# Hybrid RG-LRU and HGRN2 layer with squared-ReLU MLP in two passes

A Trainium2 kernel in raw Bass, and a series of changes to it. Each change is traced through the code, then its result is given.

The kernel runs one layer over two token passes (`TH` = 1024 and 1072 columns), streaming 96 weight blocks through two slots. In pass 0 sync loads a block into `w_st`, the scalar engine rounds it into `w_hi` and raises `w_split`, gpsimd subtracts to get `w_lo` and raises `w_ready`, and sync stores both halves so that pass 1 can reload them. The tensor engine multiplies block by block into four `bank` tensors, and between half units it runs pieces of the per-head attention and recurrence into four `aux` banks. `number_aux` gives every use of an `aux` bank a number in schedule order. `aux_done` counts fills, `aux_free` counts emptyings of each bank, and `open_bank` waits for the use four numbers back before it fills a bank again.

## The inputs

The reference program's inputs, by name, type and shape:

~~~text
x_prompt: float32 [1, 2048, 1024]
x_sample: float32 [8, 4, 1024]
state_rglru_h: float32 [1, 8, 512]
state_rglru_conv: float32 [1, 8, 3, 512]
state_hgrn2: float32 [1, 8, 4, 128, 128]
meta_tokens: float32 [16, 1024]
ln_mix: float32 [1, 1024]
w_in: float32 [1, 1024, 3072]
conv_w: float32 [1, 4, 512]
conv_b: float32 [1, 512]
w_rg_a: float32 [1, 8, 64, 64]
b_rg_a: float32 [1, 8, 64]
w_rg_x: float32 [1, 8, 64, 64]
b_rg_x: float32 [1, 8, 64]
rg_lambda: float32 [1, 512]
hgrn_lb: float32 [1, 512]
hgrn_norm: float32 [1, 128]
w_out: float32 [1, 1024, 1024]
ln_mlp: float32 [1, 1024]
w_up: float32 [1, 1024, 4096]
w_down: float32 [1, 4096, 1024]
ln_final: float32 [1024]
~~~

## The kernel

This version passes the check below. Parts that the changes do not touch are left out, as marked.

~~~python
from contextlib import ExitStack
import numpy as np
import concourse.bass as bass
from concourse import mybir
F32 = mybir.dt.float32
F32R = mybir.dt.float32r
I32 = mybir.dt.int32
ALU = mybir.AluOpType
ACT = mybir.ActivationFunctionType
P = 128
DM = 1024
KB = DM // P
META, SEQ = 16, 2048
NSEQ, SLEN = 8, 4
NSMP = NSEQ * SLEN
HEADS = 4
CH = 128
LEVELS = 7
TAPS = 4
FF_GROUPS = 4
EPS = 1e-6
F_MIN = 1e-30
QSCALE = float(P) ** -0.5
TH = [1024, META + SEQ - 1024 + NSMP]
NP = [1024, META + SEQ - 1024]
TAIL = NP[1] - 1024
T8 = TAIL + NSMP
TMAX = TH[1]
TILES = [[(0, 512), (512, 512)], [(0, 358), (358, 358), (716, 356)]]
NT = [2, 3]
NCH = 8
BLOCKS = 96
V, G, XA, F, Q = range(5)
GA0, OUT0, MLP0 = 20, 24, 32
OUT_ORDER = [0, 1, 2, 4, 5, 6, 7, 3]
PC = {}
# ... lines 37 to 41 left out
NPARAM = _at
def unit_no(p, blk, t):
    return p * BLOCKS * NT[0] + blk * NT[p] + t
def tile_no(p, t, b):
    return KB * (NT[0] * p + t) + b + 1
def final_no(p, m, t):
    return KB * NT[0] * p + m * NT[p] + t + 1
def sum_no(p, m, t):
    return (KB - 1) * NT[0] * p + (m - 1) * NT[p] + t + 1
def post_no(p, kind, i, t):
    base = p * 16 * NT[0]
    return base + (i * 3 + kind) * NT[p] + t if kind < 3 else base + (12 + i) * NT[p] + t
RG_STEPS = [
# ... lines 55 to 58 left out
def rg_at(p, i, name):
    return p * 4 * len(RG_STEPS[0]) + i * len(RG_STEPS[p]) + RG_STEPS[p].index(name) + 1
S_STEPS = [["s0", "s1", "s2", "s3", "s5", "s6", "s7"],
           ["vm", "s0", "s1", "s2", "s3", "s5", "s6", "s7", "smul"]]
def s_at(p, i, name):
    return p * 4 * len(S_STEPS[0]) + i * len(S_STEPS[p]) + S_STEPS[p].index(name) + 1
O_STEPS = 4
PREP_STEPS = 25
PIECES = ["VT", "D"] + [f"L{l}" for l in range(1, 8)] + ["KT", "U", "O", "SS", "S1", "S2", "S3"]
SLOTS = [dict(zip(range(16), PIECES)),
         dict(zip([0, 4, 5, 6, 8, 9, 10, 12, 13, 14, 15, 16, 18, 19, 21, 22], PIECES))]
GATE_SLOT = [16, 24]
SQUARES_AFTER = {1: [0], 2: [1], 3: [2], 4: [3], 5: [4, 5], 6: [6, 7]}
RS_SLOT = [7, 1]
FINAL_SLOTS = {3: ("NF", 0), 4: ("FN", 0), 5: ("FN", 1), **{8 + b: ("FY", b) for b in range(8)}}
def schedule(p):
    out = []
    for i in range(HEADS + 1):
        blks = [5 * i + b for b in range(5)] if i < HEADS else [GA0 + c for c in range(4)]
        s = 0
        for blk in blks:
            for t in range(NT[p]):
                for half in range(2):
                    pieces = []
                    if p and i == 0 and s in FINAL_SLOTS:
                        pieces.append(FINAL_SLOTS[s])
                    if i == 0 and s == RS_SLOT[p]:
                        pieces.append(("RS", 0))
                    if i >= 1 and s in SLOTS[p]:
                        pieces.append((SLOTS[p][s], i - 1))
                    if i < HEADS and s == GATE_SLOT[p]:
                        pieces.append(("GATE", i))
                    out.append((i, blk, t, half, pieces))
                    s += 1
    return out
def aux_uses(p, name):
    if name in ("FN", "FY", "S1", "S2", "S3"):
        return 0
    if name in ("RS", "N2", "NF"):
        return NT[p]
    if name == "GATE":
        return 2 * NT[p]
    if name[0] == "L":
        return 1 + (p == 1 and int(name[1]) <= 4)
    if name == "U":
        return 2 + 3 * p
    return 2 + p
def number_aux():
    at, n, seen = {}, 0, []
    for p in range(2):
        order = [(name, i) for *_, pieces in schedule(p) for name, i in pieces] + [("N2", 0)] + [("NF", 0)] * p
        for name, i in order:
            own = p
            if name == "NF":
                own = len(seen)
                seen.append(name)
            at[(own, name, i)] = n
            n += aux_uses(own, name)
    return at
AUX = number_aux()
def build(nc, ins, outs):
    (xT, wall, par_d, wra_d, wrx_d, h0_d, cs_d, ss_d, ident_d, mask_d, smask_d) = ins
    (y_d, hp_d, cp_d, sp_d, hs_d, csn_d, ssn_d) = outs
    kept_hi = nc.dram_tensor("kept_hi", [BLOCKS, P, DM], F32, kind="Internal").ap()
    kept_lo = nc.dram_tensor("kept_lo", [BLOCKS, P, DM], F32, kind="Internal").ap()
    with ExitStack() as ctx:
        def sb(name, shape, dt=F32, stack=ctx):
            return stack.enter_context(nc.sbuf_tensor(name, shape, dt))
        def sem(name):
            return ctx.enter_context(nc.semaphore(name))
        a_hi = sb("a_hi", [P, KB, TMAX], F32R)
        a_lo = sb("a_lo", [P, KB, TMAX], F32R)
        xy = sb("xy", [P, KB, TMAX])
        w_st = sb("w_st", [P, 2, DM])
        w_hi = sb("w_hi", [P, 2, DM], F32R)
        w_lo = sb("w_lo", [P, 2, DM], F32R)
        rs = sb("rs", [P, TMAX])
        tmp = sb("tmp", [P, 2, 512])
        state = sb("state", [P, HEADS, P])
        ident = sb("ident", [P, P])
        ones = sb("ones", [P, P])
        par = sb("par", [P, NPARAM])
        eps = sb("eps", [P, 1])
        sp = sb("sp", [P, 4, 4])
        lbv = sb("lbv", [P, 2, 4])
        hprev = sb("hprev", [P, 4])
        xhist = sb("xhist", [P, 4, TAPS - 1])
        w_ra = sb("w_ra", [P, 4, P])
        w_rx = sb("w_rx", [P, 4, P])
        with ExitStack() as r:
            q = sb("q", [P, TMAX], stack=r)
            k = sb("k", [P, TMAX], stack=r)
            f = sb("f", [P, TMAX], stack=r)
            v = sb("v", [P, TMAX], stack=r)
            gate = sb("gate", [P, 2, TMAX], stack=r)
            with ExitStack() as r2:
                xs = sb("xs", [P, KB, TMAX], stack=r2)
            v_tok = sb("v_tok", [P, 9, P], stack=r)
            k_tok = sb("k_tok", [P, 9, P], stack=r)
            attn = sb("attn", [P, TMAX], stack=r)
            s_in = sb("s_in", [P, 9, P], stack=r)
            s_smp = sb("s_smp", [P, NSEQ, P], stack=r)
            xpad = sb("xpad", [P, TAPS - 1 + NP[1]], stack=r)
            xc = sb("xc", [P, TMAX], stack=r)
            ta = sb("ta", [P, TMAX], stack=r)
            ea = sb("ea", [P, TMAX], stack=r)
            spad = sb("spad", [P, 4, NSEQ, TAPS - 1 + SLEN], stack=r)
            h0 = sb("h0", [P, 4, NSEQ], stack=r)
            hout = sb("hout", [P, 4, NSEQ], stack=r)
            ncs = sb("ncs", [P, 4, NSEQ, TAPS - 1], stack=r)
            fold = sb("fold", [P, NSEQ], stack=r)
            mask = sb("mask", [P, P + LEVELS * 64], I32, stack=r)
            smask = sb("smask", [T8, NSEQ], stack=r)
        b_hi = sb("b_hi", [P, KB, TMAX], F32R)
        b_lo = sb("b_lo", [P, KB, TMAX], F32R)
        ig = k_tok[:, :, :].rearrange("p c d -> p (c d)")
        ge = xc
        sq = [q, k]
        rf = gate[:, 1, :]
        bank = [ctx.enter_context(nc.psum_tensor(f"bank{j}", [P, 512], F32)) for j in range(4)]
        aux = [ctx.enter_context(nc.psum_tensor(f"aux{j}", [P, 512], F32)) for j in range(4)]
        w_in = [sem("w_in0"), sem("w_in1")]
        w_split = sem("w_split")
        w_ready = sem("w_ready")
        w_kept = [sem("w_kept0"), sem("w_kept1")]
        w_again = [sem("w_again0"), sem("w_again1")]
        unit_done = sem("unit_done")
        bank_free = [sem(f"bank_free{j}") for j in range(4)]
        aux_done = sem("aux_done")
        aux_free = [sem(f"aux_free{j}") for j in range(4)]
        const_in = sem("const_in")
        par_in = sem("par_in")
        smp_in = sem("smp_in")
        consts = sem("consts")
        prep_act = sem("prep_act")
# ... lines 194 to 226 left out
        def evacuated(eng, u):
            eng.wait_ge(bank_free[u % 4], u // 4 + 1)
        def filled(eng, a):
            eng.wait_ge(aux_done, a + 1)
        def drained(eng, a):
            eng.wait_ge(aux_free[a % 4], a // 4 + 1)
        def col(name, j=0):
            return par[:, PC[name] + j:PC[name] + j + 1]
        def norms_before(p, which):
            return 2 * NT[0] * p + which * NT[p]
        def chunk_sets(p):
            return [(0, 4), (4, 4)] + ([(8, 1)] if p else [])
        def span(c, n=1):
            return (CH * c, CH * c + (CH * n if c < NCH else T8))
        def rows(c):
            return CH if c < NCH else T8
        block = ctx.enter_context(nc.Block())
        @block.sync
        def _(sync):
            def load(m, slot):
                sync.dma_start(w_st[:, slot, :], wall[m]).then_inc(w_in[slot], 16)
            def keep(m, slot):
                sync.dma_start(kept_hi[m], w_hi[:, slot, :].bitcast(F32)).then_inc(w_kept[slot], 16)
                sync.dma_start(kept_lo[m], w_lo[:, slot, :].bitcast(F32)).then_inc(w_kept[slot], 16)
            for j in range(2):
                load(j, j)
            with sync.Fori(0, BLOCKS // 2 - 1) as i:
                for j in range(2):
                    sync.wait_ge(w_ready, 2 * i + (j + 1))
                    load(2 * i + (2 + j), j)
                    keep(2 * i + j, j)
            for j in range(2):
                sync.wait_ge(w_ready, BLOCKS - 1 + j)
                keep(BLOCKS - 2 + j, j)
        @block.gpsimd
        def _(pool):
            pool.memset(ones[:, :], 1.0).then_inc(consts, 1)
            pool.memset(eps[:, :], EPS).then_inc(consts, 1)
            pool.memset(hprev[:, :], 0.0).then_inc(consts, 1)
            pool.memset(xhist[:, :, :], 0.0).then_inc(consts, 1)
            pool.memset(state[:, :, :], 0.0).then_inc(consts, 1)
            def split(slot, n):
                pool.wait_ge(w_split, n + 1)
                pool.tensor_tensor(w_lo[:, slot, :], w_st[:, slot, :], w_hi[:, slot, :].bitcast(F32),
                                   ALU.subtract).then_inc(w_ready, 1)
            pool.wait_ge(consts, 1)
            for j in range(2):
                split(j, j)
            with pool.Fori(1, BLOCKS // 2) as i:
                for j in range(2):
                    pool.wait_ge(w_kept[j], 32 * i)
                    pool.wait_ge(unit_done, 2 * NT[0] * i + unit_no(0, j - 1, 0))
                    split(j, 2 * i + j)
            def reload(m, slot):
                pool.dma_start(w_hi[:, slot, :], kept_hi[m]).then_inc(w_again[slot], 16)
                pool.dma_start(w_lo[:, slot, :], kept_lo[m]).then_inc(w_again[slot], 16)
            for j in range(2):
                pool.wait_ge(w_kept[j], 32 * (BLOCKS // 2))
                pool.wait_ge(unit_done, unit_no(0, BLOCKS + j - 1, 0))
                reload(j, j)
            with pool.Fori(1, BLOCKS // 2) as i:
                for j in range(2):
                    pool.wait_ge(unit_done, 2 * NT[1] * i + unit_no(1, j - 1, 0))
                    reload(2 * i + j, j)
        @block.tensor
        def _(pe):
            def weights(p, blk):
                if p:
                    pe.wait_ge(w_again[blk % 2], 32 * (blk // 2 + 1))
                else:
                    pe.wait_ge(w_ready, blk + 1)
            def half_unit(u, slot, hi, lo, c0, n, korder, half, ready=None, first=0):
                ps = bank[u % 4][:, 0:n]
                for j in range(4 * half, 4 * half + 4):
# ... lines 301 to 308 left out
                if half:
                    mm.then_inc(unit_done, 1)
            def open_bank(a):
                if a >= 4:
                    drained(pe, a - 4)
                return aux[a % 4]
            def ones_sum(a, src, c0, n):
                pe.matmul(open_bank(a)[:, 0:n], ones[:, :], src[:, c0:c0 + n], start=True,
                          stop=True).then_inc(aux_done, 1)
            def final_sums(p):
                pe.wait_ge(f_sum, KB * sum(NT[:p + 1]))
                for t, (c0, w) in enumerate(TILES[p]):
                    ones_sum(AUX[(p, "NF", 0)] + t, rf, c0, w)
            def piece(p, name, i):
# ... lines 323 to 332 left out
                elif name == "VT":
                    for t in range(NT[p]):
                        evacuated(pe, unit_no(p, 5 * i + V, t))
                    for s, (c, m) in enumerate(chunk_sets(p)):
                        ps = open_bank(a + s)
                        for j in range(m):
                            lo_, hi_ = span(c + j)
                            mm = pe.transpose(ps[0:rows(c), j * P:(j + 1) * P], v[:, lo_:hi_], ident[:, :])
                        mm.then_inc(aux_done, 1)
                elif name == "D":
                    for t in range(NT[p]):
                        pe.wait_ge(post, post_no(p, 2, i, t) + 1)
                    for s, (c, m) in enumerate(chunk_sets(p)):
                        ps = open_bank(a + s)
                        for j in range(m):
                            lo_, hi_ = span(c + j)
                            mm = pe.matmul(ps[0:rows(c), j * P:j * P + rows(c)], k[:, lo_:hi_], q[:, lo_:hi_],
                                           start=True, stop=True)
                        mm.then_inc(aux_done, 1)
                elif name[0] == "L":
                    lv = int(name[1])
                    x = 1 << (lv - 1)
                    pe.wait_ge(level, 8 * n + lv)
                    ps = open_bank(a)
                    qv = q[:, 0:CH * NCH].rearrange("p (c n h x) -> p c n h x", c=NCH, h=2, x=x)
                    for c in range(NCH):
                        mm = pe.matmul(ps[:, 64 * c:64 * c + 64], k[:, CH * c:CH * c + CH], qv[:, c, :, 1, :],
                                       start=True, stop=True)
                    mm.then_inc(aux_done, 1)
                    if p and lv <= 4:
                        w = T8 if lv <= 2 else TAIL
                        q8 = q[:, CH * NCH:CH * NCH + w].rearrange("p (n h x) -> p n h x", h=2, x=x)
                        pe.matmul(open_bank(a + 1)[0:w, 0:w // 2], k[:, CH * NCH:CH * NCH + w], q8[:, :, 1, :],
                                  start=True, stop=True).then_inc(aux_done, 1)
                elif name == "KT":
                    pe.wait_ge(level, 8 * n + 8)
                    for s, (c, m) in enumerate(chunk_sets(p)):
                        ps = open_bank(a + s)
                        for j in range(m):
                            lo_, hi_ = span(c + j)
                            mm = pe.transpose(ps[0:rows(c), j * P:(j + 1) * P], k[:, lo_:hi_], ident[:, :])
                        mm.then_inc(aux_done, 1)
                elif name == "U":
                    for s in range(len(chunk_sets(p))):
                        drained(pe, AUX[(p, "VT", i)] + s)
                        drained(pe, AUX[(p, "KT", i)] + s)
                    for s, (c, m) in enumerate(chunk_sets(p)):
                        ps = open_bank(a + s)
                        for j in range(m):
                            r_ = CH if c < NCH else TAIL
                            mm = pe.matmul(ps[:, j * P:(j + 1) * P], k_tok[0:r_, c + j, :], v_tok[0:r_, c + j, :],
                                           start=True, stop=True)
                        mm.then_inc(aux_done, 1)
                    if p:
                        pe.wait_ge(s_step, s_at(p, i, "vm"))
                        for s in range(2):
                            pe.matmul(open_bank(a + 3 + s)[:, :], k_tok[0:T8, 8, :], tmp[0:T8, s, :],
                                      start=True, stop=True).then_inc(aux_done, 1)
                elif name == "O":
                    pe.wait_ge(s_step, s_at(p, i, "s7"))
                    if p:
                        drained(pe, AUX[(p, "U", i)] + 1)
                    for s, (c, m) in enumerate(chunk_sets(p)):
                        ps = open_bank(a + s)
                        for j in range(m):
                            lo_, hi_ = span(c + j)
                            out = ps[:, j * P:j * P + rows(c)]
                            if c < NCH:
                                pe.matmul(out, s_in[:, c + j, :], q[:, lo_:hi_], start=True, stop=False)
                                mm = pe.matmul(out, v_tok[:, c + j, :], attn[:, lo_:hi_], start=False, stop=True)
                                continue
                            pe.wait_ge(s_load, 16 * (i + 1))
                            pe.matmul(out, v_tok[0:T8, 8, :], attn[0:T8, lo_:hi_], start=True, stop=False,
                                      skip_group_check=True)
                            pe.matmul(ps[:, 0:TAIL], s_in[:, 8, :], q[:, lo_:lo_ + TAIL], start=False,
                                      stop=False, skip_group_check=True)
                            for b in range(NSEQ):
                                o_ = TAIL + SLEN * b
                                mm = pe.matmul(ps[:, o_:o_ + SLEN], s_smp[:, b, :],
                                               q[:, lo_ + o_:lo_ + o_ + SLEN], start=False,
                                               stop=(b == NSEQ - 1), skip_group_check=True)
                        mm.then_inc(aux_done, 1)
                elif name == "SS":
                    for s, (c, m) in enumerate(chunk_sets(p)):
# ... lines 417 to 419 left out
                elif name == "GATE":
                    pe.wait_ge(rg_step, rg_at(p, i, "sc3" if p else "c3"))
                    for t, (c0, w) in enumerate(TILES[p]):
                        for g, wt in enumerate((w_ra, w_rx)):
                            ps = open_bank(a + 2 * t + g)
                            pe.matmul(ps[:, 0:w], wt[:, i, :], xc[:, c0:c0 + w], start=True,
                                      stop=True).then_inc(aux_done, 1)
            def open_unit(u):
                if u >= 4:
                    evacuated(pe, u - 4)
# ... lines 430 to 478 left out
        def _(act):
            def fn(out, in_, func, **kw):
                return nc.scalar.activation(out, in_, func, **kw)
            act.dma_start(par[:, :], par_d).then_inc(par_in, 16)
            def round_weights(n):
                act.wait_ge(w_in[n % 2], 16 * (n // 2 + 1))
                if n >= 2:
                    act.wait_ge(w_kept[n % 2], 32 * (n // 2))
                    act.wait_ge(unit_done, unit_no(0, n - 1, 0))
                fn(w_hi[:, n % 2, :], w_st[:, n % 2, :], ACT.Copy).then_inc(w_split, 1)
            def round_weights_mlp(g, stage, qd, j):
                n0 = MLP0 + 8 * stage + j
                act.wait_ge(w_in[j % 2], 128 * g + 32 * qd + 16 * (n0 // 2 + 1))
                act.wait_ge(w_kept[j % 2], 256 * g + 64 * qd + 32 * (n0 // 2))
                act.wait_ge(unit_done, 16 * NT[0] * g + 4 * NT[0] * qd + unit_no(0, n0 - 1, 0))
                fn(w_hi[:, j % 2, :], w_st[:, j % 2, :], ACT.Copy).then_inc(w_split, 1)
            def load_x(p, dst, b):
                x0 = TH[0] * p
                act.dma_start(dst[:, b, 0:TH[p]], xT[b, :, x0:x0 + TH[p]]).then_inc(x_in[b], 16)
            for t, (c0, w) in enumerate(TILES[0]):
                for b in range(KB):
# ... lines 500 to 503 left out
            def store(p, b, c0, w):
                x0 = TH[0] * p
                act.dma_start(y_d[b, :, x0 + c0:x0 + c0 + w], xy[:, b, c0:c0 + w]).then_inc(stored, 16)
            def input_square(p, b):
                act.wait_ge(x_in[b], 16 * (2 * p + 1))
                if p == 0:
                    act.wait_ge(x_in2[b], 16)
                if b >= 2:
                    act.wait_ge(x_acc, KB * p + b - 1)
                fn(sq[b % 2][:, 0:TH[p]], xs[:, b, 0:TH[p]], ACT.Square).then_inc(x_sq, 1)
            def input_squares(p):
                for b in range(KB):
                    input_square(p, b)
            def load_small(p):
                act.dma_start(mask[:, :], mask_d).then_inc(smp_in, 16)
                if p == 0:
                    return
                act.dma_start(smask[:, :], smask_d).then_inc(smp_in, 16)
                act.dma_start(h0[:, :, :], h0_d).then_inc(smp_in, 16)
                act.dma_start(spad[:, :, :, 0:TAPS - 1], cs_d).then_inc(smp_in, 16)
            def load_state(i):
                act.dma_start(s_smp[:, :, :], ss_d[i]).then_inc(s_load, 16)
            def rms_tiles(p, a, dst):
                for t, (c0, w) in enumerate(TILES[p]):
                    filled(act, a + t)
                    fn(dst[:, c0:c0 + w], aux[(a + t) % 4][:, 0:w], ACT.Sqrt, bias=eps[:, 0:1],
                       scale=1.0 / DM).then_inc(aux_free[(a + t) % 4], 1)
            def piece(p, name, i):
                a = AUX.get((p, name, i))
                n = 4 * p + i
                if name == "RS":
                    act.wait_ge(consts, 5)
                    rms_tiles(p, a, rs)
                elif name == "NF":
                    rms_tiles(0, AUX[(0, "NF", 0)], rf)
                elif name == "FY":
                    act.wait_ge(y_out, i + 1)
                    store(0, i, 0, TH[0])
                elif name in ("VT", "KT"):
                    dst = v_tok if name == "VT" else k_tok
                    if name == "VT" and i > 0:
                        filled(act, AUX[(p, "O", i - 1)] + 1 + p)
                    if name == "KT" and i > 0:
                        filled(act, AUX[(p, "U", i - 1)] + aux_uses(p, "U") - 1)
                    if name == "KT":
                        act.wait_ge(rg_step, rg_at(p, i, "scan"))
                    for s, (c, m) in enumerate(chunk_sets(p)):
                        filled(act, a + s)
                        fn(dst[0:rows(c), c:c + m, :],
                           aux[(a + s) % 4][0:rows(c), 0:m * P].rearrange("p (c d) -> p c d", d=P),
                           ACT.Copy).then_inc(aux_free[(a + s) % 4], 1)
                elif name == "O":
                    filled(act, a + len(chunk_sets(p)) - 1)
                    if p and i == 0:
                        act.wait_ge(stored, 16 * KB)
                    for s, (c, m) in enumerate(chunk_sets(p)):
                        lo_, hi_ = span(c, m)
                        ps = aux[(a + s) % 4][:, 0:hi_ - lo_]
                        fn(xy[:, i, lo_:hi_], ps, ACT.Copy)
                        fn(q[:, lo_:hi_], ps, ACT.Square).then_inc(aux_free[(a + s) % 4], 1)
                    if p and i + 1 < HEADS:
                        act.wait_ge(s_step, s_at(p, i, "smul"))
# ... lines 566 to 570 left out
                elif name == "SS":
                    act.wait_ge(rg_step, rg_at(p, i, "scan"))
                    for s, (c, m) in enumerate(chunk_sets(p)):
                        lo_, hi_ = span(c, m)
                        filled(act, a + s)
                        fn(ea[:, lo_:hi_], aux[(a + s) % 4][:, 0:hi_ - lo_], ACT.Sqrt, bias=eps[:, 0:1],
                           scale=1.0 / P).then_inc(aux_free[(a + s) % 4], 1)
                elif name == "GATE":
                    if i > 0:
                        act.wait_ge(rg_step, rg_at(p, i - 1, "scan"))
                        filled(act, AUX[(p, "U", i - 1)] + aux_uses(p, "U") - 1)
                    for t, (c0, w) in enumerate(TILES[p]):
                        for g, (dst, b) in enumerate(((ta, "b_ra"), (ig, "b_rx"))):
                            u = a + 2 * t + g
                            filled(act, u)
                            fn(dst[:, c0:c0 + w], aux[u % 4][:, 0:w], ACT.Sigmoid,
                               bias=col(b, i)).then_inc(aux_free[u % 4], 1)
                    for t in range(NT[p]):
                        drained(act, a + 2 * t)
# ... lines 590 to 592 left out
                    fn(ea[:, 0:TH[p]], ta[:, 0:TH[p]], ACT.Exp, scale=sp[:, 3, i:i + 1])
                    fn(ta[:, 0:TH[p]], ta[:, 0:TH[p]], ACT.Tanh, scale=sp[:, 2, i:i + 1]).then_inc(rg_act, 1)
                    act.wait_ge(rg_step, rg_at(p, i, "v"))
                    fn(ea[:, 0:TH[p]], ea[:, 0:TH[p]], ACT.Sqrt, scale=-1.0).then_inc(rg_act, 1)
            def unit_fn(p, it, blk, t):
                u = unit_no(p, blk, t)
# ... lines 599 to 700 left out
                def squared_relu(g, qd):
                    for j in range(4):
                        if p == 0:
                            round_weights_mlp(g, 0, qd, j + 1)
                        for t, (c0, w) in enumerate(TILES[p]):
                            lu = j * nt + t
                            act.wait_ge(bank_free[lu % 4], 4 * nt * g + nt * qd + (ub + lu // 4 + 1))
                            z = tmp[:, lu % 2, 0:w]
                            fn(a_hi[:, 4 * qd + j, c0:c0 + w], z, ACT.Square)
                            fn(z, z, ACT.Square).then_inc(h_sq, 1)
# ... lines 711 to 749 left out
        def _(dve):
            tt, ts, stt = dve.tensor_tensor, dve.tensor_scalar, dve.scalar_tensor_tensor
            count = {"prep": 0}
            def prep_step(ins):
                count["prep"] += 1
                ins.then_inc(prep, 1)
                dve.wait_ge(prep, count["prep"])
            def rg(p, i, name, ins):
                ins.then_inc(rg_step, 1)
                dve.wait_ge(rg_step, rg_at(p, i, name))
            def invert_tile(p, a, t, dst):
                c0, w = TILES[p][t]
                drained(dve, a + t)
                dve.reciprocal(dst[:, c0:c0 + w], dst[:, c0:c0 + w]).then_inc(rf_ready if dst is rf else rs_ready, 1)
            def invert(p, which, a):
                for t in range(NT[p]):
                    invert_tile(p, a, t, rs)
                dve.wait_ge(rs_ready, norms_before(p, which) + NT[p])
            def scale_out(p, b, c0, w):
                y = xy[:, b, c0:c0 + w]
                stt(y, y, col("ln_final", b), rf[:, c0:c0 + w], ALU.mult, ALU.mult).then_inc(y_out, 1)
            def add_input_square(p, b):
                th = TH[p]
                dve.wait_ge(x_sq, KB * p + b + 1)
                if b == 0:
                    ins = dve.tensor_copy(rs[:, 0:th], sq[0][:, 0:th])
                else:
                    dve.wait_ge(x_acc, KB * p + b)
                    ins = tt(rs[:, 0:th], rs[:, 0:th], sq[b % 2][:, 0:th], ALU.add)
                ins.then_inc(x_acc, 1)
            def merge(p, head, lv):
                x = 1 << (lv - 1)
                n = TH[p] if lv <= 2 else (NP[p] if lv <= 4 else CH * NCH)
                qv, kv, fv = (b[:, 0:n].rearrange("p (n h x) -> p n h x", h=2, x=x) for b in (q, k, f))
                left, right = fv[:, :, 0, x - 1:x], fv[:, :, 1, x - 1:x]
                shape = [P, n // (2 * x), x]
                tt(qv[:, :, 1, :], qv[:, :, 1, :], left.broadcast_to(shape), ALU.mult)
                tt(kv[:, :, 0, :], kv[:, :, 0, :], right.broadcast_to(shape), ALU.mult).then_inc(spread, 1)
                dve.wait_ge(spread, LEVELS * head + lv)
                return tt(right, right, left, ALU.mult)
            def place(p, lv, a):
                if lv == 0:
                    for s, (c, m) in enumerate(chunk_sets(p)):
                        filled(dve, a + s)
                        r_ = rows(c)
                        lo_, hi_ = span(c, m)
                        mk = mask[0:r_, 0:r_].rearrange("p (o t) -> p o t", o=1).broadcast_to([r_, m, r_])
                        dve.copy_predicated(attn[0:r_, lo_:hi_].rearrange("p (c t) -> p c t", c=m), mk,
                                            aux[(a + s) % 4][0:r_, 0:m * r_].rearrange(
                                                "p (c t) -> p c t", c=m)).then_inc(aux_free[(a + s) % 4], 1)
                    return
                x = 1 << (lv - 1)
                m0 = P + 64 * (lv - 1)
                parts = [(a, P, 0, CH * NCH, NCH)]
                if p and lv <= 4:
                    w = T8 if lv <= 2 else TAIL
                    parts.append((a + 1, w, CH * NCH, CH * NCH + w, 1))
                for u, r_, lo_, hi_, nc_ in parts:
                    filled(dve, u)
                    w = (hi_ - lo_) // nc_ // 2
                    dst = attn[0:r_, lo_:hi_].rearrange("p (c n h x) -> p c n h x", c=nc_, h=2, x=x)[:, :, :, 1, :]
                    src = aux[u % 4][0:r_, 0:w * nc_].rearrange("p (c n x) -> p c n x", c=nc_, x=x)
                    mk = mask[0:r_, m0:m0 + w].rearrange("p (o n x) -> p o n x", o=1, x=x)
                    dve.copy_predicated(dst, mk.broadcast_to([r_, nc_, w // x, x]), src).then_inc(aux_free[u % 4], 1)
            def piece(p, name, i):
                a = AUX.get((p, name, i))
# ... lines 816 to 818 left out
                    invert(p, 0, a)
                elif name == "FN":
                    invert_tile(0, AUX[(0, "NF", 0)], i, rf)
                elif name == "FY":
                    dve.wait_ge(rf_ready, NT[0])
                    scale_out(0, i, 0, TH[0])
                elif name == "D":
                    if i > 0:
                        filled(dve, AUX[(p, "O", i - 1)] + 1 + p)
                    place(p, 0, a)
                    dve.wait_ge(post, post_no(p, 2, i, NT[p] - 1) + 1)
                    tt(q[:, 0:th], q[:, 0:th], f[:, 0:th], ALU.mult).then_inc(level, 1)
                elif name[0] == "L":
                    lv = int(name[1])
                    dve.wait_ge(level, 8 * n + lv)
                    place(p, lv, a)
                    merge(p, n, lv).then_inc(level, 1)
                elif name == "KT" and p:
                    drained(dve, AUX[(p, "VT", i)] + 2)
                    if i > 0:
                        dve.wait_ge(s_store, 16 * i)
                    dve.wait_ge(post, post_no(p, 0, min(i + 1, HEADS - 1), NT[p] - 1) + 1)
                    vm = tmp[0:T8, :, :].rearrange("p a (b d) -> p (a b) d", d=P)
                    tt(vm, v_tok[0:T8, 8:9, :].broadcast_to([T8, NSEQ, P]),
                       smask[0:T8, :].rearrange("p (b o) -> p b o", o=1).broadcast_to([T8, NSEQ, P]),
                       ALU.mult).then_inc(s_step, 1)
                elif name == "U":
                    dve.wait_ge(level, 8 * n + 8)
                    if i > 0:
                        filled(dve, AUX[(p, "O", i - 1)] + 1 + p)
                    dve.tensor_copy(s_in[:, 0, :], state[:, i, :]).then_inc(s_step, 1)
                    last = NCH + p
                    for c in range(last):
# ... lines 852 to 861 left out
                        if c % 4 == 3 or c == NCH:
                            ins.then_inc(aux_free[u % 4], 1)
                        else:
                            ins.then_inc(s_step, 1)
                    if p:
                        filled(dve, a + 4)
                        dve.wait_ge(s_load, 16 * (i + 1))
                        tot = f[:, NP[1] + SLEN - 1:TH[1]:SLEN].rearrange("p (b o) -> p b o", o=1)
                        new = tmp[:, :, :].rearrange("p a (b d) -> p (a b) d", d=P)
                        tt(new, s_smp[:, :, :], tot.broadcast_to([P, NSEQ, P]), ALU.mult).then_inc(s_step, 1)
                        dve.wait_ge(s_step, s_at(p, i, "smul"))
                        for s in range(2):
                            tt(tmp[:, s, :], tmp[:, s, :], aux[(a + 3 + s) % 4][:, :], ALU.add).then_inc(
                                aux_free[(a + 3 + s) % 4], 1)
                elif name in ("S1", "S2"):
# ... lines 877 to 886 left out
                elif name == "GATE":
                    dve.wait_ge(rg_act, 2 * n + 1)
                    T, E, I = ta[:, 0:th], ea[:, 0:th], ig[:, 0:th]
# ... lines 890 to 964 left out
                def taps(out, src, names):
                    for j, name in enumerate(names):
                        wj = col("conv_w", 4 * i + j)
                        if j == 0:
                            rg(p, i, name, ts(out, src(0), wj, col("conv_b", i), ALU.mult, ALU.add))
                        else:
                            rg(p, i, name, stt(out, src(j), wj, out, ALU.mult, ALU.add))
# ... lines 972 to 1001 left out
            for p in range(2):
                th, nt = TH[p], NT[p]
                for t, (c0, w) in enumerate(TILES[p]):
                    for b in range(KB):
                        dve.wait_ge(x_hi, tile_no(p, t, b))
                        stt(a_lo[:, b, c0:c0 + w], xs[:, b, c0:c0 + w], col("ln_mix", b),
                            a_hi[:, b, c0:c0 + w].bitcast(F32), ALU.mult, ALU.subtract).then_inc(x_ready, 1)
                if p == 0:
                    for b in range(KB):
                        add_input_square(0, b)
                    rest_of_prep()
                dve.wait_ge(x_ready, tile_no(p, NT[p] - 1, KB - 1))
                dve.memset(attn[:, :], 0.0).then_inc(zeroed, 1)
                dve.wait_ge(zeroed, p + 1)
                dve.wait_ge(smp_in, 16 * (1 + 4 * p))
                dve.wait_ge(consts, 5)
                pending = []
                queue = []
                started = False
                for it, blk, t, half, pieces in schedule(p):
                    names = [n_ for n_, _ in pieces]
                    if "RS" in names:
                        piece(p, "RS", 0)
                        started = True
                    if half:
                        queue.append((it, blk, t))
                    while started and queue:
                        un = queue.pop(0)
                        read_out(p, *un)
                        if un[1] == 5 * un[0] + XA and un[0] < HEADS and un[2] == nt - 1:
                            convolve(p, un[0])
                        pending.append(un)
                        if len(pending) > 1:
                            finish_unit(p, *pending.pop(0))
                    last_of_iteration = half and t == nt - 1 and blk in (5 * it + Q, GA0 + 3)
                    if last_of_iteration:
# ... lines 1038 to 1042 left out
                for t, (c0, w) in enumerate(TILES[p]):
                    for n, b in enumerate(OUT_ORDER):
                        dve.wait_ge(y_hi, tile_no(p, t, n))
                        tt(a_lo[:, b, c0:c0 + w], xy[:, b, c0:c0 + w], a_hi[:, b, c0:c0 + w].bitcast(F32),
                           ALU.subtract).then_inc(y_ready, 1)
                for m in range(KB):
                    dve.wait_ge(x_in[m], 16 * (2 * p + 2))
                    for t, (c0, w) in enumerate(TILES[p]):
                        u = unit_no(p, OUT0 + m, t)
                        bu = KB * NT[0] * p + m * nt + t
                        x = xy[:, m, c0:c0 + w]
                        dve.wait_ge(unit_done, u + 1)
                        tt(x, x, bank[u % 4][:, 0:w], ALU.add).then_inc(bank_free[u % 4], 1)
                        dve.wait_ge(b_act, bu + 1)
                        stt(b_lo[:, m, c0:c0 + w], x, col("ln_mlp", m), b_hi[:, m, c0:c0 + w].bitcast(F32),
                            ALU.mult, ALU.subtract).then_inc(b_lo_ready, 1)
                        if m:
                            if m > 1:
# ... lines 1061 to 1066 left out
                def hidden(g, qd):
                    for j in range(4):
                        for t, (c0, w) in enumerate(TILES[p]):
                            lu = j * nt + t
                            dve.wait_ge(unit_done, 16 * nt * g + 4 * nt * qd + (ub + lu + 1))
                            z = tmp[:, lu % 2, 0:w]
                            stt(z, bank[lu % 4][:, 0:w], 0.0, rs[:, c0:c0 + w], ALU.max,
                                ALU.mult).then_inc(bank_free[lu % 4], 1)
                            dve.wait_ge(h_sq, 8 * nt * g + 4 * nt * qd + (hb + lu + 1))
                            tt(a_lo[:, 4 * qd + j, c0:c0 + w], z, a_hi[:, 4 * qd + j, c0:c0 + w].bitcast(F32),
                               ALU.subtract).then_inc(h_ready, 1)
                def add_residual(g, qd, j, t):
                    c0, w = TILES[p][t]
                    lu = j * nt + t
                    dve.wait_ge(unit_done, 16 * nt * g + 4 * nt * qd + (ub + 8 * nt + lu + 1))
                    x = xy[:, 4 * qd + j, c0:c0 + w]
                    tt(x, x, bank[lu % 4][:, 0:w], ALU.add).then_inc(bank_free[lu % 4], 1)
# ... lines 1084 to 1113 left out
    def blk(w, r0, c0):
        return w[r0:r0 + DM, c0:c0 + P].reshape(KB, P, P).transpose(1, 0, 2).reshape(P, DM)
# ... lines 1116 to 1127 left out
def _masks():
    s = np.arange(P)[:, None]
    out = [(s == np.arange(P)[None, :])]
    j = np.arange(64)[None, :]
    for lv in range(1, LEVELS + 1):
        x = 1 << (lv - 1)
        t = (j // x) * 2 * x + x + j % x
        out.append((s // (2 * x) == t // (2 * x)) & (s % (2 * x) < x))
    return np.concatenate(out, axis=1).astype(np.int32)
def kernel(x_prompt, x_sample, state_rglru_h, state_rglru_conv, state_hgrn2, meta_tokens, ln_mix, w_in, conv_w,
# ... lines 1138 to 1141 left out
    A = np.asarray
    x = np.concatenate([A(meta_tokens), A(x_prompt)[0], A(x_sample).reshape(NSMP, DM)], axis=0)
    cols = lambda a, n: A(a).reshape(n, P).T
    def diagonal(w):
        w = A(w)[0]
        out = np.zeros((P, 4, P), w.dtype)
        for h in range(8):
            r0 = 64 * (h % 2)
            out[r0:r0 + 64, h // 2, r0:r0 + 64] = w[h]
        return out
# ... lines 1152 to 1175 left out
    ins = [nc.dram_tensor(f"in_{n}", a.shape, mybir.dt.from_np(a.dtype), kind="ExternalInput").ap()
           for n, a in arrays.items()]
    outputs = [nc.dram_tensor(f"out_{n}", s, F32, kind="ExternalOutput").ap() for n, s in outs.items()]
# ... lines 1179 to 1191 left out
~~~

## The check

Each version is built for the chip and then run in the instruction-level simulator with its race detector on. The run must end, and the outputs must be finite and agree with the reference within bounds. A version can fail by a data race (a PSUM bank conflict among them), a semaphore race, a deadlock, NaN or inf, wrong values, a read of memory that it has not written, or a refusal by the build. The simulator fills memory that was never written with NaN and refuses most reads of bytes that still belong to an earlier tile.

## Change 1, to the kernel above

This one passes the check and is taken as given; some later changes start from it.

~~~diff
--- before.py
+++ after.py
@@ -16,6 +16,7 @@
 HEADS = 4
 CH = 128
 LEVELS = 7
+DIRECT = 6
 TAPS = 4
 FF_GROUPS = 4
 EPS = 1e-6
@@ -272,10 +273,9 @@
             pool.wait_ge(consts, 1)
             for j in range(2):
                 split(j, j)
-            with pool.Fori(1, BLOCKS // 2) as i:
+            pool.wait_ge(w_ready, OUT0)
+            with pool.Fori(OUT0 // 2, BLOCKS // 2) as i:
                 for j in range(2):
-                    pool.wait_ge(w_kept[j], 32 * i)
-                    pool.wait_ge(unit_done, 2 * NT[0] * i + unit_no(0, j - 1, 0))
                     split(j, 2 * i + j)
             def reload(m, slot):
                 pool.dma_start(w_hi[:, slot, :], kept_hi[m]).then_inc(w_again[slot], 16)
@@ -356,8 +356,14 @@
                     ps = open_bank(a)
                     qv = q[:, 0:CH * NCH].rearrange("p (c n h x) -> p c n h x", c=NCH, h=2, x=x)
                     for c in range(NCH):
-                        mm = pe.matmul(ps[:, 64 * c:64 * c + 64], k[:, CH * c:CH * c + CH], qv[:, c, :, 1, :],
-                                       start=True, stop=True)
+                        if lv < DIRECT:
+                            mm = pe.matmul(ps[:, 64 * c:64 * c + 64], k[:, CH * c:CH * c + CH], qv[:, c, :, 1, :],
+                                           start=True, stop=True)
+                            continue
+                        for b in range(CH // (2 * x)):
+                            s0 = 2 * x * b
+                            mm = pe.matmul(ps[s0:s0 + x, x * c:x * c + x], k[:, CH * c + s0:CH * c + s0 + x],
+                                           qv[:, c, b, 1, :], start=True, stop=True)
                     mm.then_inc(aux_done, 1)
                     if p and lv <= 4:
                         w = T8 if lv <= 2 else TAIL
@@ -390,6 +396,8 @@
                                       start=True, stop=True).then_inc(aux_done, 1)
                 elif name == "O":
                     pe.wait_ge(s_step, s_at(p, i, "s7"))
+                    for lv in range(DIRECT, LEVELS + 1):
+                        drained(pe, AUX[(p, f"L{lv}", i)])
                     if p:
                         drained(pe, AUX[(p, "U", i)] + 1)
                     for s, (c, m) in enumerate(chunk_sets(p)):
@@ -539,6 +547,16 @@
                 elif name == "FY":
                     act.wait_ge(y_out, i + 1)
                     store(0, i, 0, TH[0])
+                elif name[0] == "L" and int(name[1]) >= DIRECT:
+                    x = 1 << (int(name[1]) - 1)
+                    nb = CH // (2 * x)
+                    filled(act, a)
+                    for b in range(nb):
+                        s0 = 2 * x * b
+                        dst = attn[s0:s0 + x, 0:CH * NCH].rearrange("p (c t) -> p c t", c=NCH)
+                        ins = fn(dst[:, :, s0 + x:s0 + 2 * x],
+                                 aux[a % 4][s0:s0 + x, 0:x * NCH].rearrange("p (c t) -> p c t", c=NCH), ACT.Copy)
+                    ins.then_inc(aux_free[a % 4], 1)
                 elif name in ("VT", "KT"):
                     dst = v_tok if name == "VT" else k_tok
                     if name == "VT" and i > 0:
@@ -831,7 +849,10 @@
                 elif name[0] == "L":
                     lv = int(name[1])
                     dve.wait_ge(level, 8 * n + lv)
-                    place(p, lv, a)
+                    if lv < DIRECT:
+                        place(p, lv, a)
+                    else:
+                        filled(dve, a)
                     merge(p, n, lv).then_inc(level, 1)
                 elif name == "KT" and p:
                     drained(dve, AUX[(p, "VT", i)] + 2)
@@ -1019,6 +1040,12 @@
                 queue = []
                 started = False
                 for it, blk, t, half, pieces in schedule(p):
+                    if p == 0 and 0 < blk < OUT0 - 1 and t == 0 and half == 0:
+                        n = blk + 1
+                        dve.wait_ge(w_ready, n)
+                        dve.wait_ge(w_split, n + 1)
+                        tt(w_lo[:, n % 2, :], w_st[:, n % 2, :], w_hi[:, n % 2, :].bitcast(F32),
+                           ALU.subtract).then_inc(w_ready, 1)
                     names = [n_ for n_, _ in pieces]
                     if "RS" in names:
                         piece(p, "RS", 0)
~~~

## Change 2, to the kernel above

~~~diff
--- before.py
+++ after.py
@@ -1019,6 +1019,11 @@
                 queue = []
                 started = False
                 for it, blk, t, half, pieces in schedule(p):
+                    if p == 0 and 0 < blk < OUT0 - 1 and t == 0 and half == 0:
+                        n = blk + 1
+                        dve.wait_ge(w_split, n + 1)
+                        tt(w_lo[:, n % 2, :], w_st[:, n % 2, :], w_hi[:, n % 2, :].bitcast(F32),
+                           ALU.subtract).then_inc(w_ready, 1)
                     names = [n_ for n_, _ in pieces]
                     if "RS" in names:
                         piece(p, "RS", 0)
~~~

The change has the vector engine compute `w_lo` and increment `w_ready` for blocks 2 to 23 in pass 0, while the gpsimd loop of `split` calls stays as it was. Two things are to be checked: whether each block raises `w_ready` exactly once, and whether all writes to one slot of `w_lo` are ordered against each other and against its readers.

The gpsimd loop `pool.Fori(1, BLOCKS // 2)` still calls `split` for blocks 2 to 95, and the new lines split blocks 2 to 23 once more. `w_ready` therefore gets 2 + 94 + 22 = 118 increments for 96 blocks, and blocks 2 to 23 raise it twice.

Take block 2 in slot 0. Once `round_weights(2)` brings `w_split` to 3, both engines are released; neither waits for the other. gpsimd finishes its `split` and raises `w_ready` to 3. That meets sync's wait `2 * i + (j + 1)` at i = 1, j = 0, and sync issues `load(4, 0)`, which overwrites `w_st[:, 0, :]`. The vector engine's subtraction for block 2 reads that same slot, and its `w_split` wait reaches back only to the load of block 2. Nothing orders its read before the load of block 4.

The writes of `w_lo` slot 0 by the two engines are unordered as well, and the doubled count would let the tensor engine start block 3 early. That early start needs a fourth count, whereas the read of `w_st` is already exposed at the third. The subtraction can take block 4's bytes.

Verdict: it fails with a data race.

Result: the version failed with a data race.

~~~text
RaceCondition: Single-core race (core 0)
READ(w_st) without proper synchronization with prior op WRITE(w_st) that updates w_in0 to 48, but this READ only waited on w_in0 >= 32. The prior op is SDMA packets on HWDGE queue of SP (qSPDynamicHW) engines 0,1,2,3,4,5,6,7,8,9,10,11,12,13,14,15 (#8 on engine 0).
Prior Instruction I-70 :  SP DMACopy out=[dt.float32@w_st_set:[[2048, 128], [1, 1024]], R64[SP_bcreg0_lo:SP_bcreg0_hi]] in=[dt.float32@in_wall_set:R[SP_tmp_68][[1024, 128], [1, 1024]], R64[SP_bcreg0_lo:SP_bcreg0_hi]] queue=qSPDynamicHW mode=Copy oob_is_err=True cce_op=AluOpType.bypass single_packet=False ant_dge_precooked=True  update:S[w_in0]+=16
[cut]
~~~

## Change 3, on top of change 1

~~~diff
--- before.py
+++ after.py
@@ -849,10 +849,7 @@
                 elif name[0] == "L":
                     lv = int(name[1])
                     dve.wait_ge(level, 8 * n + lv)
-                    if lv < DIRECT:
-                        place(p, lv, a)
-                    else:
-                        filled(dve, a)
+                    place(p, lv, a)
                     merge(p, n, lv).then_inc(level, 1)
                 elif name == "KT" and p:
                     drained(dve, AUX[(p, "VT", i)] + 2)
~~~

The change makes the vector engine call `place` for every level again, while the scalar engine's copy for levels from `DIRECT` up remains. Two things are to be checked: whether each `aux` use at levels 6 and 7 raises `aux_free` exactly once, and whether `place` reads only what the blockwise matmuls wrote and writes `attn` in order with the scalar engine's copy.

In pass 0, head 0, level 6 is use 15 in `aux[3]` and level 7 is use 16 in `aux[0]`. The scalar engine's last copy raises `aux_free[a % 4]`, and `place` raises `aux_free[u % 4]` for the same use. Each use is counted twice, so `open_bank(19)`, which wants `aux_free[3]` at 4, can pass after uses 3, 7, 11 and only one of the two readers of use 15.

The blockwise matmuls of level 6 wrote columns 0-255 on partitions 0-31 and 64-95. `place` reads `aux[u % 4][0:r_, 0:w * nc_]`, 128 partitions by 512 columns in a 64-column layout, so its values would not match either.

Both faults follow the reads themselves, and those break first. The vector engine's `filled(dve, u)` and the scalar engine's `filled(act, a)` both wait for `aux_done` at 16, and no line makes either wait for the other. Their reads of `aux[3]` share partitions 0-31. The Trainium skill's page "PSUM — Partial Sum Buffer" says that two engines on one bank and quadrant at once collide, reads included, and mostly get wrong data.

Verdict: it fails with a data race.

Result: the version failed with a data race.

~~~text
PsumBankConflict: PSUM bank conflict (core 0): Activation READ(aux3) and the earlier DVE READ(aux3) both use PSUM bank 7, partitions 0-31, and nothing orders them: the earlier instruction is DVE instruction #120 and engine Activation is only synchronized with DVE instructions through #118. Two engines may not access one 2048-byte PSUM bank within the same 32-partition quadrant at the same time, reads included and whether or not their bytes overlap (here partitions 0-127 on DVE and 0-31 on Activation): the bank is one single-ported RAM per partition and the hardware does not arbitrate. On trn2 the NEFF runs to completion and NRT reports TRAINIUM_NC_ERROR_TYPE_PSUM_COLLISION (NRT_EXEC_COMPLETED_WITH_ERR, code 1004), a colliding read can return corrupted data and a colliding Activation or DVE write is mostly dropped; measured for every pairing of a PE write, an Activation read or write and a DVE read or write in one block, clean across quadrants and across banks. Order the two with a semaphore wait, or put them on different banks. (neuron-cc's scheduler fences such pairs, in a pass concourse does not run; Tile serializes the accesses to each PSUM bank.)
[cut]
~~~

## Change 4, on top of change 1

~~~diff
--- before.py
+++ after.py
@@ -396,8 +396,6 @@
                                       start=True, stop=True).then_inc(aux_done, 1)
                 elif name == "O":
                     pe.wait_ge(s_step, s_at(p, i, "s7"))
-                    for lv in range(DIRECT, LEVELS + 1):
-                        drained(pe, AUX[(p, f"L{lv}", i)])
                     if p:
                         drained(pe, AUX[(p, "U", i)] + 1)
                     for s, (c, m) in enumerate(chunk_sets(p)):
~~~

The change removes the tensor engine's `drained` waits on the `L6` and `L7` uses at the start of `O`. Two things are to be checked: whether another wait on the tensor engine's path to `O` orders its reads of `attn` after the scalar engine's `L6` and `L7` copies, and whether each bank those levels fill is still drained before `open_bank` reuses it.

The scalar engine raises `aux_free[a % 4]` on the last copy of a level. The Trainium skill's page "PSUM — Partial Sum Buffer" gives ScalarE a strict FIFO queue, so that count also covers level 6's first copy. In pass 0, head 0, L6 is use 15, L7 is 16, KT is 17-18, U is 19-20 and O is 21-22. U calls `open_bank(19)` and `open_bank(20)`, which wait through `drained(pe, a - 4)` for `aux_free[3]` at 4 and `aux_free[0]` at 5: exactly uses 15 and 16. U precedes O on the tensor engine.

In pass 1 KT takes three numbers and U five. With L6 at a and L7 at a + 1, KT's third `open_bank(a + 4)` drains L6 and U's first `open_bank(a + 5)` drains L7, again before O. The pieces from L6 to U are adjacent for every head, since GATE sits at slots 16 and 24. The removed waits repeated these.

Bank reuse rests on `open_bank` itself, which the diff leaves alone: each fill still waits for the use four numbers back. Both the reads of `attn` and the refills stay ordered.

Verdict: it passes the check.

Result: the version passed the check.

## Change 5, to the kernel above

~~~diff
--- before.py
+++ after.py
@@ -272,10 +272,9 @@
             pool.wait_ge(consts, 1)
             for j in range(2):
                 split(j, j)
-            with pool.Fori(1, BLOCKS // 2) as i:
+            pool.wait_ge(w_ready, OUT0)
+            with pool.Fori(OUT0 // 2, BLOCKS // 2) as i:
                 for j in range(2):
-                    pool.wait_ge(w_kept[j], 32 * i)
-                    pool.wait_ge(unit_done, 2 * NT[0] * i + unit_no(0, j - 1, 0))
                     split(j, 2 * i + j)
             def reload(m, slot):
                 pool.dma_start(w_hi[:, slot, :], kept_hi[m]).then_inc(w_again[slot], 16)
@@ -1019,6 +1018,11 @@
                 queue = []
                 started = False
                 for it, blk, t, half, pieces in schedule(p):
+                    if p == 0 and 0 < blk < OUT0 - 1 and t == 0 and half == 0:
+                        n = blk + 1
+                        dve.wait_ge(w_split, n + 1)
+                        tt(w_lo[:, n % 2, :], w_st[:, n % 2, :], w_hi[:, n % 2, :].bitcast(F32),
+                           ALU.subtract).then_inc(w_ready, 1)
                     names = [n_ for n_, _ in pieces]
                     if "RS" in names:
                         piece(p, "RS", 0)
~~~

The change moves the `w_lo` splits of blocks 2 to 23 to the vector engine, each behind a `w_split` wait, and starts the gpsimd loop at `OUT0` without its `w_kept` and `unit_done` waits. Two things are to be checked: whether the two engines' increments of `w_ready` are ordered at both handovers, and whether `w_split` implies that the slot of `w_lo` is stored and no longer read.

gpsimd raises `w_ready` for blocks 0 and 1, the vector engine for blocks 2 to 23, gpsimd again from 24. The second handover has `pool.wait_ge(w_ready, OUT0)`, and 24 needs all 2 + 22 earlier increments, so it is ordered.

At the first handover the vector engine waits only for `w_split` at 3. Behind that, `round_weights(2)` waited for `w_in[0]` at 32, `w_kept[0]` at 32 and `unit_done` at 2. `load(2, 0)`, `keep(0, 0)` and the units of block 0 each need `w_ready` at 1 only. gpsimd's `split(1, 1)` may still be running, so the vector engine's increment for block 2 can be the second one. Sync's wait at i = 0, j = 1 is for `w_ready` at 2, and either increment can meet it. Sync would then issue `load(3, 1)` over the `w_st` slot gpsimd is reading, and `keep(1, 1)` of an unfinished `w_lo`.

`w_split` at n + 1 does imply a stored and idle slot, since `round_weights(n)` waits for the stores and units of block n - 2. The second place holds; the count does not say whose split is done.

Verdict: it fails with a semaphore race.

Result: the version failed with a semaphore race.

~~~text
SemaphoreRace: DVE (I-8969) increments semaphore 103:w_ready from 2 to 3 and is not ordered after SP (I-12157)'s wait for it >= 2, which can be met by Pool (I-110) (incremented it to 2) and also by this update: on hardware the wait may pass after either.
~~~
